# A change to a kernel

A Trainium2 kernel in raw Bass. Each change is traced through the code before it is run; then its result is given, and at the end why.

## The inputs

From the reference program:

~~~python
D_MODEL = 1024
BATCH = 1
SEQ = 512
DEPTH = 1
SSD_EXPAND = 2
D_INNER = SSD_EXPAND * D_MODEL
SSD_HEAD_DIM = 64
SSD_HEADS = D_INNER // SSD_HEAD_DIM
SSD_GROUPS = 4
SSD_HEADS_PER_GROUP = SSD_HEADS // SSD_GROUPS
D_STATE = 128
CONV_WIDTH = 4
CHUNK = 128
D_CONV = D_INNER + 2 * SSD_GROUPS * D_STATE
POOL_WIDTH = D_MODEL
POOL_WINDOWS = (2, 4, 8, 16)
POOL_GROUPS = len(POOL_WINDOWS)
POOL_GROUP_DIM = POOL_WIDTH // POOL_GROUPS
N_BRANCHES = 2
D_IN_PROJ = D_INNER + D_CONV + SSD_HEADS + POOL_WIDTH + N_BRANCHES * D_MODEL
N_EXPERTS = 32
TOP_K = 4
D_EXPERT = D_MODEL
SWIGLU_LIMIT = 7.0
SWIGLU_ALPHA = 1.702
MOE_BLOCK = 128
D_PLE = 256
EPS = 1e-6
kernel_name = "hybrid_ssd_pool_moe_block"
_drawn_inputs = setup_inputs
def setup_inputs(seed: int = 0) -> dict:
    key = jax.random.key(seed)
    ks = jax.random.split(key, 32)
    f32 = jnp.float32
    nrm = lambda k, shape, s: jax.random.normal(k, shape, f32) * s
    gain = lambda k, shape: 1.0 + 0.02 * jax.random.normal(k, shape, f32)
    dt_init = jnp.exp(jax.random.uniform(ks[7], (DEPTH, SSD_HEADS), f32, np.log(1e-3), np.log(1e-1)))
    return {
        "x": nrm(ks[0], (BATCH, SEQ, D_MODEL), 1.0),
        "p": nrm(ks[1], (DEPTH, BATCH, SEQ, D_PLE), 1.0),
        "mix_norm_g": gain(ks[2], (DEPTH, D_MODEL)),
        "w_in": nrm(ks[3], (DEPTH, D_MODEL, D_IN_PROJ), D_MODEL ** -0.5),
        "conv_w": nrm(ks[4], (DEPTH, CONV_WIDTH, D_CONV), CONV_WIDTH ** -0.5),
        "conv_b": nrm(ks[5], (DEPTH, D_CONV), 0.02),
        "dt_bias": dt_init + jnp.log(-jnp.expm1(-dt_init)),
        "a_log": jnp.log(jax.random.uniform(ks[8], (DEPTH, SSD_HEADS), f32, 1.0, 16.0)),
        "d_skip": gain(ks[9], (DEPTH, SSD_HEADS)),
        "ssd_norm_g": gain(ks[10], (DEPTH, D_INNER)),
        "w_ssd_out": nrm(ks[11], (DEPTH, D_INNER, D_MODEL), D_INNER ** -0.5),
        "pool_w": nrm(ks[12], (DEPTH, POOL_GROUPS, POOL_GROUP_DIM, POOL_GROUP_DIM), POOL_GROUP_DIM ** -0.5),
        "pool_scale": gain(ks[13], (DEPTH, POOL_WIDTH)),
        "w_mix_out": nrm(ks[14], (DEPTH, D_MODEL, D_MODEL), D_MODEL ** -0.5),
        "ffn_norm_g": gain(ks[15], (DEPTH, D_MODEL)),
        "w_router": nrm(ks[16], (DEPTH, D_MODEL, N_EXPERTS), D_MODEL ** -0.5),
        "b_router": nrm(ks[17], (DEPTH, N_EXPERTS), 0.01),
        "w_gate_up": nrm(ks[18], (DEPTH, N_EXPERTS, D_MODEL, 2 * D_EXPERT), D_MODEL ** -0.5),
        "b_gate_up": nrm(ks[19], (DEPTH, N_EXPERTS, 2 * D_EXPERT), 0.02),
        "w_down": nrm(ks[20], (DEPTH, N_EXPERTS, D_EXPERT, D_MODEL), D_EXPERT ** -0.5),
        "b_down": nrm(ks[21], (DEPTH, N_EXPERTS, D_MODEL), 0.02),
        "ple_norm_g": gain(ks[22], (DEPTH, D_MODEL)),
        "w_ple_gate": nrm(ks[23], (DEPTH, D_MODEL, D_MODEL), D_MODEL ** -0.5),
        "w_ple_proj": nrm(ks[24], (DEPTH, D_PLE, D_MODEL), D_PLE ** -0.5),
        "final_norm_g": gain(ks[25], (D_MODEL,)),
    }
def setup_inputs(seed=0):
    import zlib
    import numpy as np
    out = dict(_drawn_inputs(seed))
    spreads = {}
    factors = {'d_skip': 3.636,
     'b_router': 3.105,
     'b_gate_up': 6.429,
     'b_down': 7.399,
     'ple_norm_g': 46.752,
     'final_norm_g': 7.863}
    for name, (base, spread) in spreads.items():
        noise = np.random.default_rng([zlib.crc32(name.encode()), seed]).standard_normal(out[name].shape)
        drawn = base * np.exp(spread * noise) if base else spread * noise
        out[name] = __import__('jax').numpy.asarray(drawn.astype(out[name].dtype))
    for name, factor in factors.items():
        out[name] = (out[name] * factor).astype(out[name].dtype)
    return out
~~~

## The kernel

This version passes the check below. Parts that the changes do not touch are left out, as marked.

~~~python
import math
import numpy as np
from contextlib import ExitStack
import concourse.bass as bass
from concourse import mybir
F32 = mybir.dt.float32
BF16 = mybir.dt.bfloat16
I32 = mybir.dt.int32
U32 = mybir.dt.uint32
F32R = mybir.dt.float32r
ACT = mybir.ActivationFunctionType
ALU = mybir.AluOpType
AX = mybir.AxisListType
P = 128
SEQ = 512
CH = SEQ // P
DM = 1024
KD = DM // P
# ... lines 19 to 25 left out
CT = 24
EPS = 1e-6
NE = 32
TOPK = 4
PASSES = SEQ // P
# ... lines 31 to 39 stand in the diff
Z0, X0 = 0, DI
B0 = X0 + DI
# ... lines 42 to 44 left out
GS0 = U0 + DM
GP0 = GS0 + DM
# ... lines 47 to 51 left out
        self.eng, self.sem, self.n, self.base = eng, sem, 0, 0
# ... lines 53 to 99 left out
LAST_TILE |= {"M0": ("MO", 3, 1), "M1": ("MO", 3, 1), "PJ": ("PP", 3, 1)}
LOADS = weight_order()
# ... lines 102 to 108 stand in the diff
            final_norm_g, out):
    ctx = ExitStack()
    with ctx:
        top = [-(-nc.sbuf_base // 64) * 64]
        def here(name, shape, dt):
            off = top[0]
            top[0] = -(-(off + int(np.prod(shape[1:])) * mybir.dt.size(dt)) // 64) * 64
            assert top[0] <= nc.sbuf_usable_end, name
            return nc.alloc_sbuf_tensor_at(name, shape, dt, offset=off)
        def sem(name):
            return ctx.enter_context(nc.semaphore(name))
        ident = here("ident", [P, P], F32)
# ... lines 121 to 129 left out
        sel = here("sel", [3 * NE, NE], BF16)
        bparts = here("bparts", [3 * NE, 3 * DM], BF16)
# ... lines 132 to 134 left out
        tok_idx = here("tok_idx", [P, NE + 1], I32)
        dst_idx = here("dst_idx", [P, NE], I32)
# ... lines 137 to 165 left out
        X = here("X", [P, CH, DM], F32)
# ... lines 167 to 209 left out
        ring = [here(f"ring{i}", [P, 2 * DM], F32) for i in range(RING)]
        split_h = [here(f"split_h{i}", [P, 2 * DM], F32R) for i in range(SPLIT)]
        split_l = [here(f"split_l{i}", [P, 2 * DM], F32R) for i in range(SPLIT)]
# ... lines 213 to 221 stand in the diff
        experts_end = top[0]
        onehot = [here(f"onehot{i}", [P, CH, P], BF16) for i in range(2)]
        icur = here("icur", [P, 1], I32)
        dcur = here("dcur", [P, 1], I32)
        wpg = [here(f"wpg{i}", [P, KD, 512], F32) for i in range(2)]
# ... lines 227 to 236 left out
        x2 = [here(f"x2_{i}", [P, DM], F32) for i in range(CH)]
        h3 = [here(f"h3_{i}", [P, DM], F32) for i in range(2)]
        h3T = [here(f"h3T{i}", [P, KD, P], F32) for i in range(2)]
        ogain = here("ogain", [P, DM], F32)
        gt = [here(f"gt{i}", [P, DM], F32) for i in range(2)]
        junk3 = here("junk3", [P, DM], F32)
# ... lines 243 to 253 stand in the diff
        y_rows = nc.dram_tensor("y_rows", [ROWS, DM], F32, kind="Internal").ap()
        x_v = x[0].rearrange("(c p) d -> p c d", p=P)
        out_v = out[0].rearrange("(c p) d -> p c d", p=P)
        win_v = w_in[0].rearrange("(k p) f -> p k f", p=P)
        gates_v = win_v[:, :, GS0:GS0 + 2 * DM].rearrange("p k (s f) -> p k s f", s=2)
# ... lines 259 to 286 left out
        logits_mm, chosen_done, rank_mm = sem("logits_mm"), sem("chosen_done"), sem("rank_mm")
# ... lines 288 to 299 stand in the diff
                                                             (nc.sync, "sp"))}
# ... lines 301 to 305 left out
        ft_done, ft_free, pg_done, pg_read, o_done = sem("ft_done"), sem("ft_free"), sem("pg_done"), sem("pg_read"), sem("o_done")
# ... lines 307 to 325 left out
        def alone(eng):
            eng.sem_inc(passed[eng.engine], 1)
# ... lines 328 to 330 left out
                    "C": lambda: cT[g % 2][:, :]}[key[0]]()
# ... lines 332 to 339 stand in the diff
                with eng.If(rows > j * P):
# ... lines 341 to 343 left out
        def _(sp):
            for c in range(CH):
                sp.dma_start(X[:, c, :], x_v[:, c, :]).then_inc(x_loaded[c], 16)
            for dst, src in ((praw1[0:8, :], mix_norm_g[0]), (praw1[8:104, :], conv_w[0].rearrange("t f -> (t f)")),
                             (praw1[104:128, :], conv_b[0]), (praw2[0:8, :], pool_scale[0]),
                             (praw2[8:24, :], ssd_norm_g[0]), (praw2[24:32, :], ple_norm_g[0])):
                sp.dma_start(dst, src.rearrange("(r q) -> r q", q=P)).then_inc(par_loaded, 16)
            for dst, src in ((dtb, dt_bias), (aexp, a_log), (dsk, d_skip), (brt, b_router)):
                sp.dma_start(dst[:, :], src[0].partition_broadcast(P)).then_inc(par_loaded, 16)
            sp.dma_start(wr[:, :, :], w_router[0].rearrange("(k p) e -> p k e", p=P)).then_inc(par_loaded, 16)
            sp.dma_start(wdt[:, :, :], win_v[:, :, DT0:DT0 + HEADS]).then_inc(dtw_loaded, 16)
            for m in range(3):
                rows = slice(m * NE, m * NE + NE)
                sp.dma_start(braw[rows, 0:2 * DM], b_gate_up[0]).then_inc(bias_loaded, 16)
                sp.dma_start(braw[rows, 2 * DM:], b_down[0]).then_inc(bias_loaded, 16)
            def load(k, s):
# ... lines 360 to 362 left out
                if k[:2] == "BC":
                    v = full.rearrange("p (k s f) -> p s k f", k=KD, s=2)
                    for i, col in enumerate((B0, C0)):
                        sp.dma_start(v[:, i], win_v[:, :, col + n * P:col + n * P + P]).then_inc(w_loaded[s], 16)
                elif k == "PW":
                    v = full.rearrange("p (g i o) -> p g i o", g=4, i=2)
                    for g in range(4):
                        sp.dma_start(v[:, g], pool_w[0, g].rearrange("(i p) o -> p i o", p=P)).then_inc(w_loaded[s], 16)
# ... lines 371 to 376 left out
                elif k[0] == "G":
                    v = full.rearrange("p (k s f) -> p s k f", k=KD, s=2)
                    for i in range(2):
                        sp.dma_start(v[:, i], gates_v[:, :, i, n * 256:n * 256 + 256]).then_inc(w_loaded[s], 16)
                elif k[0] == "M":
                    sp.dma_start(half, wmo_v[:, :, n * 512:n * 512 + 512]).then_inc(w_loaded[s], 16)
                else:
                    col = {"X": X0, "Z": Z0, "U": U0}[k[0]] + n * 512
                    sp.dma_start(half, win_v[:, :, col:col + 512]).then_inc(w_loaded[s], 16)
            last = {}
            for k, s in LOADS:
                if s in last:
                    wait_proj(sp, LAST_TILE[last[s]])
                load(k, s)
                last[s] = k
            for c in range(CH):
                sp.wait_ge(h2_done, c + 1)
                sp.dma_start(h_rows[c * P:c * P + P, :], h2[:, c, :]).then_inc(rows_stored, 16)
                sp.dma_start(x1_rows[c * P:c * P + P, :], X[:, c, :]).then_inc(rows_stored, 16)
# ... lines 396 to 422 stand in the diff
            sp.wait_ge(route_done, 1)
            for j in passes(sp):
                weights(j)
            for c in range(CH):
                sp.dma_start(x2[c][:, :], x1_rows[c * P:c * P + P, :]).then_inc(x2_loaded[c], 16)
            sp.dma_start(ogain[:, :], final_norm_g.partition_broadcast(P)).then_inc(ogain_loaded, 16)
            sp.wait_ge(moe_end, 1)
            for c in range(CH):
                rows = y_rows[c * ROWS // CH:(c + 1) * ROWS // CH, :].rearrange("(p k) d -> p k d", k=TOPK)
                for k in range(TOPK):
                    sp.dma_start(yr[c][:, k, :], rows[:, k, :]).then_inc(yr_loaded[c][k], 16)
            for c in range(CH):
                sp.wait_ge(o_done, c + 1)
                sp.dma_start(out_v[:, c, :], o_sb[c % 2][:, :]).then_inc(out_stored[c % 2], 16)
            for i in range(2):
                sp.wait_ge(out_stored[i], 16 * CH // 2)
        @block.gpsimd
        def _(pool):
# ... lines 441 to 462 left out
            pool.sem_inc(consts_done, 1)
# ... lines 464 to 480 left out
            for s in range(GR * CH):
# ... lines 482 to 496 left out
                g.tensor_tensor(heads(xdd[:, :]), heads(xdt[:, :]), spread(dstate[:, c, hs]),
                                ALU.mult).then_inc(xd_done, 1)
                if s + 2 < GR * CH:
                    row_load(s + 2)
                if gg == GR - 1:
                    for i in range(2):
                        t = 2 * c + i
                        wait_proj_read(pool, ("U", c, i))
                        src, k = 0, 1
                        for n in range(c + 1):
                            dst = 1 + n % 2
# ... lines 508 to 511 left out
                            src, k = dst, 2 * k
# ... lines 513 to 518 left out
            def gather(m, col, steps):
                if not (isinstance(m, int) and m == 0):
                    pool.wait_ge(xg_loaded, 16 * m)
                    alone(pool)
                g.tensor_copy(icur[:, :], col).then_inc(idx_done, 1)
                pool.wait_ge(idx_done, steps)
                alone(pool)
                g.indirect_dma_start(out=xg[:, :], out_offset=None, in_=h_rows,
                                     in_offset=bass.IndirectOffsetOnAxis(ap=icur[:, 0:1], axis=0),
                                     bounds_check=SEQ - 1, oob_is_err=False
                                     ).then_inc(xg_loaded, 16)
            def scatter(n, col, steps):
                pool.wait_ge(y_evac, n + 2)
                alone(pool)
                g.tensor_copy(dcur[:, :], col).then_inc(idx_done, 1)
                pool.wait_ge(idx_done, steps)
                alone(pool)
                g.indirect_dma_start(out=y_rows, out_offset=bass.IndirectOffsetOnAxis(ap=dcur[:, 0:1], axis=0),
                                     in_=y_sb[:, :], in_offset=None, bounds_check=ROWS - 1,
                                     oob_is_err=False
                                     ).then_inc(y_stored, 16)
# ... lines 540 to 552 stand in the diff
            one_pass(0)
            pool.wait_ge(route_done, 1)
            for j in passes(pool):
                pool.wait_ge(et_done, j * PASS_T)
                one_pass(j)
            pool.wait_ge(y_stored, 16 * NE)
            pool.sem_inc(moe_end, 1)
        @block.scalar
        def _(act):
# ... lines 562 to 575 left out
            a.activation(dt_v[2][:], dt_v[1][:], ACT.Exp, scale=-1.0).then_inc(dt_exp, 1)
            act.wait_ge(dt_dve, 2)
            a.activation(dt_v[4][:], dt_v[3][:], ACT.Ln).then_inc(dt_log, 1)
            def silu(key):
                wait_proj_read(act, key)
                a.activation(conv_dst(key), acc[CONVN[key] % 2][:, :], ACT.Silu).then_inc(silu_done, 1)
            def tiles(keys):
                waiting = None
                for key in keys:
# ... lines 585 to 592 left out
                    else:
# ... lines 594 to 596 left out
                        a.activation(acc[CONVN[key] % 2][:, :], pb(key)[:, :], ACT.Identity,
                                     scale=par1[:, 8 + 3 * CT + n:9 + 3 * CT + n],
                                     bias=par1[:, 104 + n:105 + n]).then_inc(acc_init, 1)
# ... lines 600 to 669 left out
            for c in range(CH):
                for h in range(2):
                    key = ("PP", c, h)
                    wait_proj(act, key)
                    free_proj(a.activation(pp[:, c, h * 512:h * 512 + 512], pb(key)[:, :], ACT.Copy), key)
# ... lines 675 to 677 left out
            act.wait_ge(logits_mm, CH)
# ... lines 679 to 735 stand in the diff
                one_pass(j)
            act.wait_ge(moe_end, 1)
            for n, (part, c) in enumerate(LAST_ORDER):
                if part == 0:
# ... lines 740 to 747 stand in the diff
                a.activation(rstd[:, c:c + 1], rstd[:, c:c + 1], ACT.Sqrt).then_inc(f_sqrt, 1)
        @block.vector
        def _(dve):
            v = nc.vector
            step = Link(dve, dve_step)
            def mean_eps(dst, src, n):
                return v.tensor_scalar(dst, src, 1.0 / n, EPS, ALU.mult, ALU.add)
            dve.wait_ge(x_squares, CH)
            mean_eps(rstd[:, :], ss[:, :], DM).then_inc(ms_done, 1)
            dve.wait_ge(x_sqrt, 1)
            step(v.reciprocal(rstd[:, :], rstd[:, :]))
            for c in range(CH):
                v.tensor_scalar(xn[:, c, :], X[:, c, :], rstd[:, c:c + 1], None, ALU.mult).then_inc(xn_done, 1)
# ... lines 761 to 789 left out
            v.scalar_tensor_tensor(dta[:], dtt[:], -1.0, every(aexp), ALU.mult, ALU.mult).then_inc(dta_done, 1)
# ... lines 791 to 818 left out
            def y_out(gg):
                for c in range(CH):
                    scaled(("y", gg, c), yT[:, 4 * gg:4 * gg + 4, c * P:c * P + P], par2[:, 8 + 4 * gg:12 + 4 * gg])
# ... lines 822 to 937 left out
            def slots(j, base):
                link = Link(dve, slot_step)
                link.base = base
                with dve.Fori(0, NE // 2) as e:
                    for i in range(2):
                        n = j * NE + e * 2 + i
                        dve.wait_ge(onehot_used, n + 1)
                        v.tensor_tensor(onehot[i][:], slotrow[:, :].unsqueeze(1).to_broadcast([P, CH, P]),
                                        rankm[:, :, bass.ds(e * 2 + i, 1)].to_broadcast([P, CH, P]),
                                        ALU.is_equal).then_inc(onehot_done, 1)
                dve.wait_ge(onehot_used, j * NE + NE + 2)
                link(v.tensor_copy(slotv[:], sl_ps[:, 0:4 * NE].rearrange("p (e f) -> p e f", f=4)))
                tok, empty = rt[0][:, 0:NE], rt[1][:, 0:NE]
                link(v.tensor_tensor(tok, slotv[:, :, 0], slotv[:, :, 1], ALU.add))
                link(v.tensor_scalar(empty, slotv[:, :, 3], -1.0, 1.0, ALU.mult, ALU.add))
                link(v.scalar_tensor_tensor(tok_idx[:, 0:NE], empty, float(SEQ), tok, ALU.mult, ALU.add))
                link(v.scalar_tensor_tensor(tok, tok, float(TOPK), slotv[:, :, 2], ALU.mult, ALU.add))
# ... lines 955 to 1010 stand in the diff
                dve.wait_ge(y_free, j * NE + 1)
                v.tensor_scalar(rankm[:], rankm[:], float(-P), None, ALU.add).then_inc(slot_step, 1)
                dve.wait_ge(slot_step, j * (per_slots + 1))
                alone(dve)
# ... lines 1015 to 1018 left out
            def root(c, k):
                r = rstd[:, c:c + 1]
                dve.wait_ge(f_squares, k)
                mean_eps(r, ss[:, c:c + 1], DM).then_inc(f_ms, 1)
# ... lines 1023 to 1025 left out
            for n, (part, c) in enumerate(LAST_ORDER):
                xx = x2[c][:, :]
                if part == 0:
                    dve.wait_ge(x2_loaded[c], 16)
                    for k in range(TOPK):
                        dve.wait_ge(yr_loaded[c][k], 16)
                        o = v.scalar_tensor_tensor(xx, yr[c][:, k, :], wts[:, c, k:k + 1], xx, ALU.mult, ALU.add)
# ... lines 1033 to 1035 left out
                    r = root(c, n + 1)
                    v.tensor_scalar(h3[c % 2][:, :], xx, r, None, ALU.mult).then_inc(h3_done, 1)
# ... lines 1038 to 1044 stand in the diff
                dve.wait_ge(pg_read, c + 1)
                gate = gt[c % 2][:, :]
                step(v.tensor_tensor(gate, gate, pp[:, c, :], ALU.mult))
                v.tensor_tensor(xx, xx, gate, ALU.add).then_inc(x3_done, 1)
# ... lines 1049 to 1051 left out
                v.scalar_tensor_tensor(o_sb[c % 2][:, :], xx, r, ogain[:, :], ALU.mult, ALU.mult).then_inc(o_done, 1)
        @block.tensor
        def _(pe):
# ... lines 1055 to 1206 left out
                    o = t.matmul(rk_ps[:, c * NE:c * NE + NE], (strict if k == c else ones)[:, :], chosen[:, k, :],
                                 start=k == 0, stop=k == c)
# ... lines 1209 to 1268 stand in the diff
                with pe.Fori(0, NE // 2) as e:
                    for i in range(2):
                        pe.wait_ge(onehot_done, j * NE + e * 2 + i + 1)
                        for c in range(CH):
# ... lines 1273 to 1287 stand in the diff
            for h in range(2):
                wait_proj_read(pe, ("PP", CH - 1, h))
# ... lines 1290 to 1295 left out
            for c in range(CH):
                pe.wait_ge(h3_done, c + 1)
                for h in range(2):
# ... lines 1299 to 1312 stand in the diff
    from concourse.bass_utils import run_bass_kernel_spmd
    nc = bacc.Bacc("TRN2", target_bir_lowering=False, num_devices=1)
    arrays, args = {}, []
    for name in ("x", "p", "mix_norm_g", "w_in", "conv_w", "conv_b", "dt_bias", "a_log", "d_skip", "ssd_norm_g",
                 "w_ssd_out", "pool_w", "pool_scale", "w_mix_out", "ffn_norm_g", "w_router", "b_router",
                 "w_gate_up", "b_gate_up", "w_down", "b_down", "ple_norm_g", "w_ple_gate", "w_ple_proj",
# ... lines 1319 to 1326 left out
~~~

## The check

Each version is built for the chip and then run in the instruction-level simulator with its race detector on. The run must end, and the outputs must be finite and agree with the reference within bounds. A version can fail by a data race, a semaphore race, a deadlock, NaN or inf, wrong values, a read of memory that it has not written, or a refusal by the build. The simulator fills memory that was never written with NaN and refuses most reads of bytes that still belong to an earlier tile.

## Change 1, to the kernel above

~~~diff
--- before.py
+++ after.py
@@ -31,9 +31,7 @@
 CHUNKS = 12
 RING = 6
 SPLIT = 3
-AHEAD = 2
-STEPS = [(0, i) for i in range(AHEAD, 10)] + [(1, i) for i in range(AHEAD)] + [(0, 10), (0, 11)]
-LAST_STEPS = [s for s in STEPS if not s[0]]
+UP, DN = 8, 4
 ROWS = SEQ * TOPK
 LIMIT, ALPHA = 7.0, 1.702
 SILU_TOP = ALPHA * LIMIT / (1.0 + math.exp(-ALPHA * LIMIT))
@@ -102,7 +100,7 @@
 SLOT = dict(LOADS)
 DMAS = {k: 2 if k[0] in "BG" else 4 if k == "PW" else 1 for k, _ in LOADS}
 LOAD_COUNT = {k: 16 * sum(DMAS[j] for j, t in LOADS[:i + 1] if t == s) for i, (k, s) in enumerate(LOADS)}
-PASS_T = 2 + 4 * NE
+PASS_T = 2 * NE
 def program(nc, x, p, mix_norm_g, w_in, conv_w, conv_b, dt_bias, a_log, d_skip, ssd_norm_g,
             w_ssd_out, pool_w, pool_scale, w_mix_out, ffn_norm_g, w_router, b_router,
             w_gate_up, b_gate_up, w_down, b_down, ple_norm_g, w_ple_gate, w_ple_proj,
@@ -213,9 +211,9 @@
         xg = here("xg", [P, DM], F32)
         xgT_h = here("xgT_h", [P, KD, P], F32R)
         xgT_l = here("xgT_l", [P, KD, P], F32R)
-        up_sb = here("up_sb", [P, 512], F32)
-        sig_sb = here("sig_sb", [P, 512], F32)
-        act_sb = here("act_sb", [P, 2, 512], F32)
+        up_sb = here("up_sb", [P, DM], F32)
+        silu_sb = here("silu_sb", [P, DM], F32)
+        act_sb = here("act_sb", [P, DM], F32)
         actT_h = here("actT_h", [P, KD, P], F32R)
         actT_l = here("actT_l", [P, KD, P], F32R)
         y_sb = here("y_sb", [P, DM], F32)
@@ -243,11 +241,14 @@
         o_sb = [here(f"o_sb{i}", [P, DM], F32) for i in range(2)]
         yr = [here(f"yr{i}", [P, TOPK, DM], F32) for i in range(CH)]
         assert top[0] <= experts_end
-        bank = [ctx.enter_context(nc.psum_tensor(f"bank{i}", [P, 512], F32)) for i in range(8)]
+        gu_ps = ctx.enter_context(nc.psum_tensor("gu_ps", [P, 2 * DM], F32))
+        et_ps = ctx.enter_context(nc.psum_tensor("et_ps", [P, DM], F32))
+        dn_ps = ctx.enter_context(nc.psum_tensor("dn_ps", [P, DM], F32))
+        bank = [t[:, i * 512:i * 512 + 512] for t, n in ((gu_ps, 4), (et_ps, 2), (dn_ps, 2)) for i in range(n)]
         pbank, tbank = bank[0:2], bank[2:4]
         cb_ps, yd_ps, yo_ps, st_ps = bank[4:8]
         lg_ps, rk_ps, cn_ps = bank[4], bank[5], bank[6]
-        gu_ps, et_ps, dn_ps, sl_ps = bank[0:4], bank[4:6], bank[6:8], bank[7]
+        sl_ps = bank[7]
         acum_rows = nc.dram_tensor("acum_rows", [HEADS, SEQ], F32, kind="Internal").ap()
         x1_rows = nc.dram_tensor("x1_rows", [SEQ, DM], F32, kind="Internal").ap()
         h_rows = nc.dram_tensor("h_rows", [SEQ, DM], F32, kind="Internal").ap()
@@ -288,12 +289,12 @@
         slot_step = sem("slot_step")
         route_in, route_exp, route_done = sem("route_in"), sem("route_exp"), sem("route_done")
         onehot_done, onehot_used, slots_done = sem("onehot_done"), sem("onehot_used"), sem("slots_done")
-        silu_gate, up_read = sem("silu_gate"), sem("up_read")
         e_loaded = [sem(f"e_loaded{i}") for i in range(RING)]
         hi_done, lo_done, et_hi = sem("hi_done"), sem("lo_done"), sem("et_hi")
         chunk_used, xg_loaded = sem("chunk_used"), sem("xg_loaded")
         et_done, et_free = sem("et_done"), sem("et_free")
-        act_done, y_evac, y_stored = sem("act_done"), sem("y_evac"), sem("y_stored")
+        silu_gate, up_read, act_done = sem("silu_gate"), sem("up_read"), sem("act_done")
+        y_evac, y_stored = sem("y_evac"), sem("y_stored")
         idx_done = sem("idx_done")
         y_free = sem("y_free")
         passed = {e.engine: sem(f"passed_{n}") for e, n in ((nc.gpsimd, "pool"), (nc.tensor, "pe"), (nc.vector, "dve"),
@@ -332,8 +333,10 @@
         def conv_tile(key):
             g = key[1]
             return {"X": 4 * g + (key[2] if len(key) > 2 else 0), "B": 16 + g, "C": 20 + g}[key[0]]
-        def raw_loaded(n, q):
-            return (n * (CHUNKS // RING) + (AHEAD + q) // RING + 1) * 32
+        def chunk_at(j, e, i):
+            return j * NE * CHUNKS + e * CHUNKS + UP + i
+        def raw_loaded(j, e, i):
+            return (j * (NE * CHUNKS // RING) + e * (CHUNKS // RING) + (UP + i) // RING + 1) * 16
         def passes(eng):
             with eng.Fori(1, PASSES) as j:
                 rows = eng.value_load(maxcount[0:1, 0:1], min_val=0, max_val=SEQ)
@@ -396,27 +399,26 @@
             sp.wait_ge(rows_stored, 16 * 2 * CH)
             sp.wait_ge(logits_mm, CH)
             wait_proj(sp, ("PP", CH - 1, 1))
-            def chunk(n, q, e, i):
-                h, r, slot = i // 4, i % 4, (AHEAD + q) % RING
-                sp.wait_ge(lo_done, n * CHUNKS + AHEAD + q + 1)
-                for k in range(2):
-                    rows = slice((2 * r + k) * P, (2 * r + k + 1) * P)
-                    if h < 2:
-                        src = w_gate_up[0, bass.ds(e, 1), rows, :].rearrange(
-                            "o p (s h f) -> (o p) s h f", s=2, h=2)[:, :, h, :]
-                        dst = ring[slot][:, k * DM:k * DM + DM].rearrange("p (s f) -> p s f", s=2)
-                    else:
-                        src = w_down[0, bass.ds(e, 1), rows, :].rearrange("o p f -> (o p) f")
-                        dst = ring[slot][:, k * DM:k * DM + DM]
-                    sp.dma_start(dst, src).then_inc(e_loaded[slot], 16)
+            def gate_up(j, e, i, of, k):
+                slot = (UP + i) % RING
+                sp.wait_ge(lo_done, chunk_at(j, e, i) + 1)
+                src = w_gate_up[0, bass.ds(of, 1), k * P:k * P + P, :].rearrange("o p f -> (o p) f")
+                sp.dma_start(ring[slot][:, :], src).then_inc(e_loaded[slot], 16)
+            def down(j, e, i, of, r):
+                slot = (UP + i) % RING
+                sp.wait_ge(lo_done, chunk_at(j, e, i) + 1)
+                src = w_down[0, bass.ds(of, 1), 2 * r * P:(2 * r + 2) * P, :].rearrange("o (k p) f -> (o p) k f", p=P)
+                sp.dma_start(ring[slot][:, :].rearrange("p (k f) -> p k f", k=2), src).then_inc(e_loaded[slot], 16)
             def weights(j):
-                for i in range(AHEAD):
-                    chunk(j * NE, i - AHEAD, 0, i)
+                for k in range(UP):
+                    gate_up(j, 0, k - UP, 0, k)
                 with sp.Fori(0, NE - 1) as e:
-                    for q, (later, i) in enumerate(STEPS):
-                        chunk(j * NE + e, q, e + later, i)
-                for q, (later, i) in enumerate(LAST_STEPS):
-                    chunk(j * NE + NE - 1, q, NE - 1, i)
+                    for k in range(UP):
+                        gate_up(j, e, k, e + 1, k)
+                    for r in range(DN):
+                        down(j, e, UP + r, e, r)
+                for r in range(DN):
+                    down(j, NE - 1, r, NE - 1, r)
                 sp.wait_ge(lo_done, (j + 1) * NE * CHUNKS + RING)
                 alone(sp)
             weights(0)
@@ -540,13 +542,19 @@
                 pool.wait_ge(y_stored, 16 * n + 16)
                 pool.sem_inc(y_free, 1)
             def one_pass(j):
-                m0, k0 = j * (NE + 1), j * (2 * NE + 1)
+                m0, k0, t0 = j * NE, j * 2 * NE, j * PASS_T
                 pool.wait_ge(slots_done, j + 1)
                 gather(m0, tok_idx[:, 0:1], k0 + 1)
-                with pool.Fori(0, NE) as e:
-                    pool.wait_ge(et_done, j * PASS_T + 2 + e * 4)
-                    gather(m0 + e + 1, tok_idx[:, bass.ds(e + 1, 1)], k0 + 2 + e * 2)
-                    scatter(j * NE + e, dst_idx[:, bass.ds(e, 1)], k0 + 3 + e * 2)
+                pool.wait_ge(et_done, t0 + 1)
+                gather(m0 + 1, tok_idx[:, 1:2], k0 + 2)
+                pool.wait_ge(et_done, t0 + 2)
+                gather(m0 + 2, tok_idx[:, 2:3], k0 + 3)
+                with pool.Fori(0, NE - 3) as e:
+                    pool.wait_ge(et_done, t0 + e * 2 + 4)
+                    gather(m0 + e + 3, tok_idx[:, bass.ds(e + 3, 1)], k0 + e * 2 + 4)
+                    scatter(j * NE + e, dst_idx[:, bass.ds(e, 1)], k0 + e * 2 + 5)
+                for e in range(NE - 3, NE):
+                    scatter(j * NE + e, dst_idx[:, e:e + 1], k0 + NE + e + 1)
             pool.sem_inc(y_free, 1)
             pool.wait_ge(rows_stored, 16 * 2 * CH)
             step(g.memset(xg[:, :], 0.0))
@@ -679,57 +687,57 @@
             act.wait_ge(h2_done, CH)
             for h in range(2):
                 act.dma_start(wpg[h][:, :, :], wpg_v[:, :, h * 512:h * 512 + 512]).then_inc(pg_loaded, 16)
-            def evacuate(u, b, dst, scale=1.0):
-                act.wait_ge(et_done, u + 1)
-                a.activation(dst, et_ps[b][:, :].rearrange("p (k t) -> p k t", k=4), ACT.Copy, scale=scale
+            def turned_high(t, dst, scale=1.0):
+                act.wait_ge(et_done, t + 1)
+                a.activation(dst[:, :, :], et_ps[:, :].rearrange("p (k t) -> p k t", k=KD), ACT.Copy, scale=scale
                              ).then_inc(et_hi, 1)
-            def high(n, q):
-                s = AHEAD + q
-                act.wait_ge(e_loaded[s % RING], raw_loaded(n, q))
-                act.wait_ge(chunk_used, n * CHUNKS + s + CHUNKS - SPLIT + 1)
+            def high(j, e, i):
+                at, s = chunk_at(j, e, i), UP + i
+                act.wait_ge(e_loaded[s % RING], raw_loaded(j, e, i))
+                act.wait_ge(chunk_used, at + CHUNKS - SPLIT + 1)
                 a.activation(split_h[s % SPLIT][:, :], ring[s % RING][:, :], ACT.Copy).then_inc(hi_done, 1)
-            def gate(n, h):
-                act.wait_ge(chunk_used, n * CHUNKS + CHUNKS + 4 * h + 4)
-                act.wait_ge(act_done, 2 * n + h + 1)
-                a.activation(sig_sb[:, :], gu_ps[2 * h][:, :], ACT.Silu, scale=ALPHA).then_inc(silu_gate, 1)
+            def gate(j, e, i, n):
+                act.wait_ge(chunk_used, chunk_at(j, e, i) + CHUNKS + 1)
+                act.wait_ge(act_done, n + 1)
+                a.activation(silu_sb[:, :], gu_ps[:, 0:DM], ACT.Silu, scale=ALPHA).then_inc(silu_gate, 1)
+            def y_out(j, e, i, n):
+                act.wait_ge(chunk_used, chunk_at(j, e, i) + CHUNKS + 1)
+                act.wait_ge(y_free, n + 1)
+                a.activation(y_sb[:, :], dn_ps[:, :], ACT.Copy).then_inc(y_evac, 1)
             def one_pass(j):
-                u0, n0 = j * PASS_T, j * NE
-                for q in range(-AHEAD, 1):
-                    high(n0, q)
-                for h in range(2):
-                    evacuate(u0 + h, h, xgT_h[:, 4 * h:4 * h + 4, :])
-                for q in range(1, 5):
-                    high(n0, q)
+                t0, n0 = j * PASS_T, j * NE
+                for i in range(3):
+                    high(j, 0, i - UP)
+                turned_high(t0, xgT_h)
+                for i in range(3, UP + 2):
+                    high(j, 0, i - UP)
+                gate(j, 0, -1, n0)
+                high(j, 0, 2)
+                turned_high(t0 + 1, xgT_h)
+                high(j, 0, 3)
+                turned_high(t0 + 2, actT_h, 1.0 / ALPHA)
+                for i in range(4, 10):
+                    high(j, 0, i)
                 def expert(e, more):
-                    n, u = n0 + e, u0 + 2 + e * 4
-                    gate(n, 0)
-                    high(n, 5)
-                    high(n, 6)
-                    evacuate(u, 0, actT_h[:, 0:4, :], 1.0 / ALPHA)
-                    high(n, 7)
-                    gate(n, 1)
-                    for h in range(2):
-                        evacuate(u + 1 + h, 1 - h, xgT_h[:, 4 * h:4 * h + 4, :])
-                    high(n, 8)
-                    high(n, 9)
+                    gate(j, e, UP - 1, n0 + e + 1)
+                    high(j, e, 10)
+                    high(j, e, 11)
                     if more:
-                        high(n, 10)
-                    evacuate(u + 3, 1, actT_h[:, 4:8, :], 1.0 / ALPHA)
+                        turned_high(t0 + 3 + e * 2, xgT_h)
+                    for i in range(12, 15):
+                        high(j, e, i)
+                    y_out(j, e, 11, n0 + e)
+                    high(j, e, 15)
+                    turned_high(t0 + 4 + e * 2 - (not more), actT_h, 1.0 / ALPHA)
                     if more:
-                        for q in range(11, 15):
-                            high(n, q)
-                    act.wait_ge(chunk_used, n * CHUNKS + CHUNKS + AHEAD + len(STEPS if more else LAST_STEPS))
-                    act.wait_ge(y_free, n + 1)
-                    a.activation(y_sb[:, 0:512], dn_ps[0][:, :], ACT.Copy)
-                    a.activation(y_sb[:, 512:], dn_ps[1][:, :], ACT.Copy).then_inc(y_evac, 1)
-                    if more:
-                        high(n + 1, 3)
-                        high(n + 1, 4)
-                with act.Fori(0, NE - 1) as e:
+                        for i in range(16, 22):
+                            high(j, e, i)
+                with act.Fori(0, NE - 2) as e:
                     expert(e, True)
-                expert(NE - 1, False)
+                expert(NE - 2, False)
+                y_out(j, NE - 1, 3, n0 + NE - 1)
+            act.sem_inc(silu_gate, 1)
             act.sem_inc(y_evac, 1)
-            act.sem_inc(silu_gate, 2)
             one_pass(0)
             act.wait_ge(route_done, 1)
             for j in passes(act):
@@ -740,8 +748,8 @@
                     act.wait_ge(x2_done, c + 1)
                 else:
                     act.wait_ge(pg_done, c + 1)
-                    a.activation(gt[c % 2][:, 0:512], gu_ps[2 * (c % 2)][:, :], ACT.Sigmoid)
-                    a.activation(gt[c % 2][:, 512:], gu_ps[2 * (c % 2) + 1][:, :], ACT.Sigmoid).then_inc(pg_read, 1)
+                    a.activation(gt[c % 2][:, 0:512], bank[2 * (c % 2)][:, :], ACT.Sigmoid)
+                    a.activation(gt[c % 2][:, 512:], bank[2 * (c % 2) + 1][:, :], ACT.Sigmoid).then_inc(pg_read, 1)
                     act.wait_ge(x3_done, c + 1)
                 a.activation(junk3[:, :], x2[c][:, :], ACT.Square, accum_out=ss[:, c:c + 1]).then_inc(f_squares, 1)
                 act.wait_ge(f_ms, n + 1)
@@ -955,56 +963,55 @@
                 v.scalar_tensor_tensor(dst_idx[:, :], empty, float(ROWS), tok, ALU.mult, ALU.add
                                        ).then_inc(slots_done, 1)
                 return link.n
-            def activate(n, h):
-                dve.wait_ge(chunk_used, n * CHUNKS + CHUNKS + 4 * h + 4)
-                v.tensor_scalar(up_sb[:, :], gu_ps[2 * h + 1][:, :], 1.0 + LIMIT, 1.0 - LIMIT, ALU.min, ALU.max
+            def up(j, e, i, n):
+                dve.wait_ge(chunk_used, chunk_at(j, e, i) + CHUNKS + 1)
+                v.tensor_scalar(up_sb[:, :], gu_ps[:, DM:], 1.0 + LIMIT, 1.0 - LIMIT, ALU.min, ALU.max
                                 ).then_inc(up_read, 1)
-                dve.wait_ge(up_read, 2 * n + h + 3)
-                dve.wait_ge(silu_gate, 2 * n + h + 3)
-                v.scalar_tensor_tensor(act_sb[:, h, :], sig_sb[:, :], SILU_TOP, up_sb[:, :], ALU.min, ALU.mult
+                dve.wait_ge(up_read, n + 2)
+                dve.wait_ge(silu_gate, n + 2)
+                v.scalar_tensor_tensor(act_sb[:, :], silu_sb[:, :], SILU_TOP, up_sb[:, :], ALU.min, ALU.mult
                                        ).then_inc(act_done, 1)
-            def low(n, q):
-                s = AHEAD + q
-                dve.wait_ge(hi_done, n * CHUNKS + s + 1)
+            def low(j, e, i):
+                at, s = chunk_at(j, e, i), UP + i
+                dve.wait_ge(hi_done, at + 1)
                 v.tensor_tensor(split_l[s % SPLIT][:, :], ring[s % RING][:, :], split_h[s % SPLIT][:, :].bitcast(F32),
                                 ALU.subtract).then_inc(lo_done, 1)
-            def evacuate(u, b, dst, high_part, scale=1.0):
-                dve.wait_ge(et_hi, u + 1)
-                v.scalar_tensor_tensor(dst, et_ps[b][:, :].rearrange("p (k t) -> p k t", k=4), scale,
-                                       high_part.bitcast(F32), ALU.mult, ALU.subtract).then_inc(et_free, 1)
+            def turned_low(t, dst, high_part, scale=1.0):
+                dve.wait_ge(et_hi, t + 1)
+                v.scalar_tensor_tensor(dst[:, :, :], et_ps[:, :].rearrange("p (k t) -> p k t", k=KD), scale,
+                                       high_part[:, :, :].bitcast(F32), ALU.mult, ALU.subtract).then_inc(et_free, 1)
             def one_pass(j):
-                u0, n0 = j * PASS_T, j * NE
-                for q in range(-AHEAD, 1):
-                    low(n0, q)
-                for h in range(2):
-                    evacuate(u0 + h, h, xgT_l[:, 4 * h:4 * h + 4, :], xgT_h[:, 4 * h:4 * h + 4, :])
-                for q in range(1, 3):
-                    low(n0, q)
+                t0, n0 = j * PASS_T, j * NE
+                for i in range(3):
+                    low(j, 0, i - UP)
+                turned_low(t0, xgT_l, xgT_h)
+                for i in range(3, UP + 2):
+                    low(j, 0, i - UP)
+                up(j, 0, -1, n0)
+                low(j, 0, 2)
+                turned_low(t0 + 1, xgT_l, xgT_h)
+                low(j, 0, 3)
+                turned_low(t0 + 2, actT_l, actT_h, 1.0 / ALPHA)
+                for i in range(4, 10):
+                    low(j, 0, i)
                 def expert(e, more):
-                    n, u = n0 + e, u0 + 2 + e * 4
-                    low(n, 3)
-                    activate(n, 0)
-                    for q in range(4, 7):
-                        low(n, q)
-                    evacuate(u, 0, actT_l[:, 0:4, :], actT_h[:, 0:4, :], 1.0 / ALPHA)
-                    low(n, 7)
-                    activate(n, 1)
-                    for h in range(2):
-                        evacuate(u + 1 + h, 1 - h, xgT_l[:, 4 * h:4 * h + 4, :], xgT_h[:, 4 * h:4 * h + 4, :])
-                    low(n, 8)
-                    low(n, 9)
+                    up(j, e, UP - 1, n0 + e + 1)
+                    low(j, e, 10)
+                    low(j, e, 11)
                     if more:
-                        low(n, 10)
-                    evacuate(u + 3, 1, actT_l[:, 4:8, :], actT_h[:, 4:8, :], 1.0 / ALPHA)
+                        turned_low(t0 + 3 + e * 2, xgT_l, xgT_h)
+                    for i in range(12, 16):
+                        low(j, e, i)
+                    turned_low(t0 + 4 + e * 2 - (not more), actT_l, actT_h, 1.0 / ALPHA)
                     if more:
-                        for q in range(11, 15):
-                            low(n, q)
-                with dve.Fori(0, NE - 1) as e:
+                        for i in range(16, 22):
+                            low(j, e, i)
+                with dve.Fori(0, NE - 2) as e:
                     expert(e, True)
-                expert(NE - 1, False)
+                expert(NE - 2, False)
+            dve.sem_inc(act_done, 1)
             dve.sem_inc(lo_done, RING)
-            dve.sem_inc(act_done, 1)
-            dve.sem_inc(up_read, 2)
+            dve.sem_inc(up_read, 1)
             per_slots = slots(0, 0)
             one_pass(0)
             for j in passes(dve):
@@ -1038,7 +1045,7 @@
                     for h in range(2):
                         dve.wait_ge(ft_done, 2 * c + h + 1)
                         v.tensor_tensor(h3T[c % 2][:, 4 * h:4 * h + 4, :],
-                                        et_ps[h][:, :].rearrange("p (k t) -> p k t", k=4),
+                                        bank[4 + h][:, :].rearrange("p (k t) -> p k t", k=4),
                                         par2[:, 24 + 4 * h:28 + 4 * h].unsqueeze(2).to_broadcast([P, 4, P]),
                                         ALU.mult).then_inc(ft_free, 1)
                     continue
@@ -1209,60 +1216,73 @@
             for c in range(CH):
                 o = t.matmul(cn_ps[:, 0:NE], ones[:, :], chosen[:, c, :], start=c == 0, stop=c == CH - 1)
             o.then_inc(rank_mm, 1)
-            def turn(u, b, blocks):
-                pe.wait_ge(et_free, u + 1)
-                for n, k in enumerate(blocks):
-                    o = t.transpose(et_ps[b][:, n * P:n * P + P], k, ident[:, :])
+            def turn(t_n, blocks):
+                pe.wait_ge(et_free, t_n + 1)
+                for k in range(KD):
+                    o = t.transpose(et_ps[:, k * P:k * P + P], blocks[:, k * P:k * P + P], ident[:, :])
                 o.then_inc(et_done, 1)
-            def bias(bnk, e, col):
-                t.matmul(bnk[:, :], sel[:, bass.ds(e, 1)].to_broadcast([3 * NE, P]), bparts[:, col:col + 512],
+            def bias(out, e, col):
+                t.matmul(out, sel[:, bass.ds(e, 1)].to_broadcast([3 * NE, P]), bparts[:, col:col + 512],
                          start=True, stop=False)
-            def products(n, q, i):
-                s = AHEAD + q
-                pe.wait_ge(lo_done, n * CHUNKS + s + RING + 1)
-                wh, wl = (w[s % SPLIT][:, :].rearrange("p (k s f) -> p k s f", k=2, s=2) for w in (split_h, split_l))
-                rows_h, rows_l = (xgT_h, xgT_l) if i < 8 else (actT_h, actT_l)
-                banks = (gu_ps[0:2], gu_ps[2:4], dn_ps)[i // 4]
+            def gate_up(j, e, i, k):
+                at, s = chunk_at(j, e, i), (UP + i) % SPLIT
+                pe.wait_ge(hi_done, at + 1)
+                for x in (xgT_h, xgT_l):
+                    for b in range(4):
+                        t.matmul(gu_ps[:, b * 512:b * 512 + 512], x[:, k, :], split_h[s][:, b * 512:b * 512 + 512],
+                                 start=False, stop=False)
+                pe.wait_ge(lo_done, at + RING + 1)
+                for b in range(4):
+                    o = t.matmul(gu_ps[:, b * 512:b * 512 + 512], xgT_h[:, k, :], split_l[s][:, b * 512:b * 512 + 512],
+                                 start=False, stop=k == KD - 1)
+                o.then_inc(chunk_used, 1)
+            def down(j, e, i, r):
+                at, s = chunk_at(j, e, i), (UP + i) % SPLIT
+                pe.wait_ge(hi_done, at + 1)
                 for k in range(2):
-                    for x, w in ((rows_h, wh), (rows_h, wl), (rows_l, wh)):
+                    for x in (actT_h, actT_l):
                         for b in range(2):
-                            o = t.matmul(banks[b][:, :], x[:, 2 * i % 8 + k, :], w[:, k, b, :], start=False,
-                                         stop=i % 4 == 3 and k == 1 and x is rows_l)
+                            t.matmul(dn_ps[:, b * 512:b * 512 + 512], x[:, 2 * r + k, :],
+                                     split_h[s][:, k * DM + b * 512:k * DM + b * 512 + 512], start=False, stop=False)
+                pe.wait_ge(lo_done, at + RING + 1)
+                for k in range(2):
+                    for b in range(2):
+                        o = t.matmul(dn_ps[:, b * 512:b * 512 + 512], actT_h[:, 2 * r + k, :],
+                                     split_l[s][:, k * DM + b * 512:k * DM + b * 512 + 512], start=False,
+                                     stop=r == DN - 1 and k == 1)
                 o.then_inc(chunk_used, 1)
-            def rows_in(u, first, m):
+            def rows_in(t_n, m):
                 pe.wait_ge(xg_loaded, 16 * m + 16)
-                for h in range(2):
-                    turn(u + h, (first + h) % 2, [xg[:, (4 * h + k) * P:(4 * h + k + 1) * P] for k in range(4)])
-            def gate_bias(n, e, h):
-                pe.wait_ge(up_read, 2 * n + h + 1)
-                pe.wait_ge(silu_gate, 2 * n + h + 1)
+                turn(t_n, xg)
+            def gate_up_bias(n, e):
+                pe.wait_ge(up_read, n + 1)
+                pe.wait_ge(silu_gate, n + 1)
+                for b in range(4):
+                    bias(gu_ps[:, b * 512:b * 512 + 512], e, b * 512)
+            def down_bias(n, e):
+                pe.wait_ge(y_evac, n + 1)
                 for b in range(2):
-                    bias(gu_ps[2 * h + b], e, b * DM + h * 512)
+                    bias(dn_ps[:, b * 512:b * 512 + 512], e, 2 * DM + b * 512)
+            def act_in(t_n, n):
+                pe.wait_ge(act_done, n + 2)
+                turn(t_n, act_sb)
             def expert(j, e, more):
-                n, u = j * NE + e, j * PASS_T + 2 + e * 4
-                for q, (later, i) in enumerate(STEPS if more else LAST_STEPS):
-                    if (later, i) == (0, 4):
-                        gate_bias(n, e, 1)
-                    if (later, i) == (0, 6):
-                        pe.wait_ge(act_done, 2 * n + 2)
-                        turn(u, 0, [act_sb[:, 0, k * P:k * P + P] for k in range(4)])
-                    if (later, i) == (0, 8):
-                        rows_in(u + 1, 1, j * (NE + 1) + e + 1)
-                        pe.wait_ge(y_evac, n + 1)
-                        for b in range(2):
-                            bias(dn_ps[b], e, 2 * DM + b * 512)
-                        pe.wait_ge(et_free, u + 3)
-                    if i == 9:
-                        products(n, q, i)
-                        pe.wait_ge(act_done, 2 * n + 3)
-                        turn(u + 3, 1, [act_sb[:, 1, k * P:k * P + P] for k in range(4)])
-                        continue
-                    if (later, i) == (1, 0):
-                        gate_bias(n + 1, e + 1, 0)
-                        pe.wait_ge(et_free, u + 5)
-                    if (later, i) == (0, 10):
-                        pe.wait_ge(et_free, u + 6)
-                    products(n, q, i)
+                n, t0 = j * NE + e, j * PASS_T + 2 + e * 2
+                gate_up_bias(n + 1, e + 1)
+                pe.wait_ge(et_free, t0 + 1)
+                for k in range(2):
+                    gate_up(j, e, k, k)
+                act_in(t0, n)
+                for k in range(2, UP):
+                    gate_up(j, e, k, k)
+                down_bias(n, e)
+                pe.wait_ge(et_free, t0 + 2)
+                for r in range(2):
+                    down(j, e, UP + r, r)
+                if more:
+                    rows_in(t0 + 1, j * NE + e + 2)
+                for r in range(2, DN):
+                    down(j, e, UP + r, r)
             def one_pass(j):
                 pe.wait_ge(y_evac, j * NE + 1)
                 alone(pe)
@@ -1273,15 +1293,25 @@
                             o = t.matmul(sl_ps[:, bass.ds((e * 2 + i) * 4, 4)], onehot[i][:, c, :],
                                          tokv[:, c, bass.ds(e * 2 + i, 1), :].squeeze(1), start=c == 0, stop=c == CH - 1)
                         o.then_inc(onehot_used, 1)
-                rows_in(j * PASS_T, 0, j * (NE + 1))
-                gate_bias(j * NE, 0, 0)
-                pe.wait_ge(et_free, j * PASS_T + 4)
-                for i in range(AHEAD):
-                    products(j * NE, i - AHEAD, i)
-                with pe.Fori(0, NE - 1) as e:
+                t0, n0 = j * PASS_T, j * NE
+                rows_in(t0, n0)
+                gate_up_bias(n0, 0)
+                pe.wait_ge(et_free, t0 + 2)
+                for k in range(UP):
+                    gate_up(j, 0, k - UP, k)
+                rows_in(t0 + 1, n0 + 1)
+                pe.wait_ge(et_free, t0 + 3)
+                alone(pe)
+                with pe.Fori(0, NE - 2) as e:
                     expert(j, e, True)
-                expert(j, NE - 1, False)
-            pe.sem_inc(et_free, 2)
+                expert(j, NE - 2, False)
+                t_last = t0 + 2 * NE - 1
+                act_in(t_last, n0 + NE - 1)
+                down_bias(n0 + NE - 1, NE - 1)
+                pe.wait_ge(et_free, t_last + 2)
+                for r in range(DN):
+                    down(j, NE - 1, r, r)
+            pe.sem_inc(et_free, 1)
             pe.sem_inc(onehot_used, 2)
             pe.sem_inc(chunk_used, CHUNKS)
             pe.wait_ge(route_done, 1)
@@ -1299,14 +1329,14 @@
                     if c:
                         pe.wait_ge(ft_free, 2 * c - 1 + h)
                     for k in range(4):
-                        o = t.transpose(et_ps[h][:, k * P:k * P + P], h3[c % 2][:, (4 * h + k) * P:(4 * h + k + 1) * P], ident[:, :])
+                        o = t.transpose(et_ps[:, (4 * h + k) * P:(4 * h + k + 1) * P], h3[c % 2][:, (4 * h + k) * P:(4 * h + k + 1) * P], ident[:, :])
                     o.then_inc(ft_done, 1)
                 pe.wait_ge(ft_free, 2 * c + 2)
                 if c >= 2:
                     pe.wait_ge(pg_read, c - 1)
                 for h in range(2):
                     for k in range(KD):
-                        o = t.matmul(gu_ps[2 * (c % 2) + h][:, :], h3T[c % 2][:, k, :], wpg[h][:, k, :], start=k == 0, stop=k == KD - 1)
+                        o = t.matmul(bank[2 * (c % 2) + h][:, :], h3T[c % 2][:, k, :], wpg[h][:, k, :], start=k == 0, stop=k == KD - 1)
                 o.then_inc(pg_done, 1)
 def kernel(**inputs):
     import concourse.bacc as bacc
~~~

### Trace

1. Hunks in order.
 - Constants: `UP, DN = 8, 4` replace the step tables, and `PASS_T = 2 * NE` is 64.
 - SBUF: `up_sb` and `silu_sb` become [P, 1024] and `act_sb` is [P, 1024].
 - PSUM: `gu_ps` covers banks 0-3, `et_ps` 4-5 and `dn_ps` 6-7, with `bank` as slices of them.
 - Semaphores: declarations are reordered only.
 - Helpers: `chunk_at` is new and `raw_loaded` is rewritten, with one DMA per chunk.
 - SP: new `gate_up`/`down` loaders and chunk order.
 - Pool: gathers run further ahead, with new `idx_done` counts.
 - ACT and DVE: new orders of high/low, gate/up, turned and `y_out`.
 - PE: new orders, with split waits on `hi_done` and `lo_done`.
 - Tail: `gu_ps`/`et_ps` indices become `bank` slices.

2. Chunk numbering. `chunk_at` is 384j + 12e + 8 + i. The first expert's gate/up rows are chunks 0..7 (i = -8..-1). Loop trip e uses i = 0..7 for expert e+1 and i = 8..11 for the down rows of e. Trip 0 covers 8..19 and trip 30 covers 368..379; the last four, `down(j, NE - 1, r, NE - 1, r)`, are 372+8+r = 380..383. All 384 appear once.

3. Are the ring counts right? SP waits `lo_done >= at + 1`. With the base `dve.sem_inc(lo_done, RING)` that means chunk at-6 has been lowered, so the slot is free. `raw_loaded` at e=30, i=15 gives (60 + 23//6 + 1)*16 = 64*16, the slot's 64th load in the pass. This closes.

4. Is the weight layout preserved? The gate/up row is 2048 wide with gate in 0..1023, as the old `s` axis had it. Bias column `b * 512` matches bank b. For down, row (2r+k)*128+p lands at `k * DM`, and PE reads `x[:, 2 * r + k, :]` against `split_h[s][:, k * DM + b * 512:...]`. They agree, and each matmul writes 512 fp32, one bank.

5. Split buffers. `high` waits `chunk_used >= at + CHUNKS - SPLIT + 1`, which is at+10. The base is 12 (`pe.sem_inc(chunk_used, CHUNKS)`), so it needs chunk at-3 consumed. PE waits `lo_done >= at + RING + 1`, the chunk's own low part. Reuse is therefore ordered.

6. First trips, order on ACT against PE. ACT lifts chunks 0..2, turn 0, then 3..9. `gate(j, 0, -1, n0)` wants `chunk_used` 20 = 12 + 8, chunk 7. Then come chunk 10 (needs 7), turn 1, chunk 11 (needs 8), turn 2 and chunks 12..17. PE runs chunks 0..7, turn 1, chunks 8 and 9, `act_in` as turn 2, then 10..15. Turn 2 needs chunks 8 and 9, both lifted before. DVE follows the same order. No cycle here.

7. Loop trip e=0 on ACT: gate needs chunk 15 used; chunk 18 needs 15, chunk 19 needs 16, turn 3, then 20, 21, 22 (needing 17, 18, 19), `y_out` (chunk 19), chunk 23, turn 4. On PE, chunks 16 and 17, turn 3, 18, 19, then in trip 1 chunks 20, 21 and turn 4. Chunk 23 needs chunk 20 used, and 20 is a gate/up chunk that PE consumes before `act_in`. So `high(j, e, 15)` ahead of `turned_high(...)` is harmless here.

8. Do turn and bias counts agree? `et_free` has base 1; turn t waits t+1 and its users wait t+2. Trip 0 waits `t0 + 1` = 3 after turn 1, and `t0 + 2` = 4 after turn 2. `up_read` and `silu_gate` have base 1, so `gate_up_bias(n + 1, ...)` waits n+2, after gate and up of n. The ACT read of banks 0-1 and the DVE read of banks 2-3 do not share a bank. DVE's `turned_low` follows `et_hi`, so the two readers of `et_ps` are ordered too.

9. Pool counts: three gathers use `idx_done` k0+1..3. The loop uses k0+2e+4 and k0+2e+5, ending at k0+61; the final scatters wait 62, 63, 64. Gather e+3 waits `et_done` 2e+4, the end of turn 2e+3, which read expert e+2's `xg`. Consistent.

10. Last trip: `expert(NE - 2, False)`, e=30, in pass 0. `more` is false, so PE does turn 62 within it, then chunks 376..379, and no row turn. After it come `act_in(t_last, ...)` with t_last = 63, `down_bias`, `pe.wait_ge(et_free, t_last + 2)`, and only then `down(j, NE - 1, r, r)`, chunks 380..383. ACT's turn index is 4 + 60 - 1 = 63, so the number agrees.

11. Does the order of step 7 still hold there? ACT runs gate, chunks 378 and 379, then i = 12..14: chunks 380, 381, 382, needing 377, 378, 379. `y_out(30)` needs chunk 379. All are reachable. Next is `high(j, e, 15)`: at = 360+8+15 = 383, so it waits `chunk_used >= 393`. After chunk 379 the count is 12 + 380 = 392. The missing increment is chunk 380's.

12. What does chunk 380 wait for? It is now a down chunk, behind `pe.wait_ge(et_free, t_last + 2)`, which is 65. That is base 1 plus 64 increments, the last from `turned_low(63)` on DVE. This waits `et_hi >= 64`, from ACT's `turned_high(63)`, which stands after `high(j, e, 15)`. ACT is parked at 393 and cannot reach it. DVE is also parked, in `low(j, e, 15)`, which waits `hi_done >= 384`.

13. Can something else break the cycle? The printed increments of `chunk_used` are the base of 12 and one per chunk; `et_free` rises by one per `turned_low` plus the base. `down_bias(31)` wants `y_evac` 32, met by `y_out(30)`, so PE does reach the `et_free` wait. The cycle is closed by real data as well: chunk 380 multiplies the last expert's `actT_h`, which only the blocked evacuation writes.

14. Remaining places. The experts' SBUF buffers grow by 4 KiB per partition; the total depends on left-out lines. The transposes in the tail index the same banks 4 and 5, and the gate matmuls banks 0..3. `act_sb` is rewritten only after the last gate/up chunk of the trip, which follows its transposes on PE. No race was found ahead of the last expert.

15. Weighing: the cycle ACT → chunk 380 → `et_free` 65 → `turned_high(63)` → ACT is certain on every schedule, in pass 0 and before any output. A space refusal is only possible. The forecast is a deadlock at the last expert.

Verdict before the run: it deadlocks (chance of passing: 3 in 100).

### Result

The version deadlocked.

~~~text
DeadlockException: Deadlock detected!
simulate(): machine quiescent with 9 timeline(s) still parked — deadlock:
  Core 0: PE waits for DVE, DVE waits for ACT, ACT waits for PE.
  The program has branches, so an instruction said to be still to come may never run.
  Core 0: PE is stuck at I-6003 (EventSemaphore, just before kernel.py:1245): et_free (Sem185) is 64 and must be >= 65. DVE I-3266 (TensorScalarPtr, kernel.py:981) would add 1, but comes 1 instruction after I-3264, where DVE is stuck; 6 more instructions would add to it.
  Core 0: DVE is stuck at I-3264 (TensorTensor, kernel.py:977): hi_done (Sem179) is 383 and must be >= 384. ACT I-1947 (Activation, kernel.py:698) would add 1, but ACT is stuck at it; 36 more instructions would add to it.
  Core 0: ACT is stuck at I-1947 (Activation, kernel.py:698): chunk_used (Sem182) is 392 and must be >= 393. PE I-6016 (Matmult, kernel.py:1250) would add 1, but comes 12 instructions after I-6003, where PE is stuck; 39 more instructions would add to it.
  Core 0: PL is stuck at I-1096 (EventSemaphore, just before kernel.py:535): y_evac (Sem189) is 32 and must be >= 33. ACT I-1952 (Activation, kernel.py:706) would add 1, but comes 3 instructions after I-1947, where ACT is stuck; 3 more instructions would add to it.
  Core 0: SP is stuck at I-422 (EventSemaphore, just after kernel.py:411): 
~~~

## Trying a fix

Step 12 found this: PE I-6003 has `et_free` 64 of 65, DVE I-3264 `hi_done` 383 of 384, ACT I-1947 `chunk_used` 392 of 393. `high(j, e, 15)` and `low(j, e, 15)` must follow the turn's evacuation on both engines. The SP entry is cut.

~~~diff
--- before.py
+++ after.py
@@ -728,6 +728,6 @@
                         high(j, e, i)
                     y_out(j, e, 11, n0 + e)
+                    turned_high(t0 + 4 + e * 2 - (not more), actT_h, 1.0 / ALPHA)
                     high(j, e, 15)
-                    turned_high(t0 + 4 + e * 2 - (not more), actT_h, 1.0 / ALPHA)
                     if more:
                         for i in range(16, 22):
@@ -1001,7 +1001,8 @@
                     if more:
                         turned_low(t0 + 3 + e * 2, xgT_l, xgT_h)
-                    for i in range(12, 16):
+                    for i in range(12, 15):
                         low(j, e, i)
                     turned_low(t0 + 4 + e * 2 - (not more), actT_l, actT_h, 1.0 / ALPHA)
+                    low(j, e, 15)
                     if more:
                         for i in range(16, 22):
~~~

Turn 63 needs only `act_done` 33 and `et_free` 64, so both evacuations run, `et_free` reaches 65, and chunk 380 releases chunk 383. In the other trips the turn stands behind gate/up chunks 0 and 1, which are already split, so the new order closes no cycle there. No count or buffer changes. The remaining risk is a fault in the last `down`, the final scatter or the tail, which the deadlock hid. Chance of passing: 90 in 100.

The patched version passed the check.

The run confirms that evacuating turn 63 ahead of chunk 383 frees the last trip, and that no fault behind the deadlock fails the check; the patched version was not run on a chip. It cures the fault but adds more order than needed: with `more` true, chunk 15 of the trip now also follows the evacuation, which gives up splitting it ahead of `act_in`. Neither hunk was tested alone.

## Why change 1 failed

An in-order engine must not wait on work that needs its own later instruction. The rule comes from the code and the message. Before the change, the last expert's high parts all stood where PE could still free their split buffers. A chip would hang as well: the waits are in the program, and the Trainium skill's hang-debugging page names unsatisfiable semaphore waits as a cause.

The trace in hindsight. The forecast before the first run was right, and steps 11 and 12 decided it. Step 1 has a slip without effect: the tail's transposes now write slices of `et_ps` itself, not `bank` slices. Step 14 left the SBUF total open because of left-out lines; the version reached the simulator, so its build did not refuse it. That step's statement that no race was found ahead of the last expert is supported by the patched version's run only with chunk 15 of each trip reordered on ACT and DVE.

To carry over. When a software pipeline is re-ordered and its last trip drops some stages, recount each prefetch in that trip: a wait that a steady trip meets with the next expert's gate/up chunk may there need a chunk that depends on a later instruction of the waiting engine.
